# A change to a kernel

A Trainium2 kernel in raw Bass for eight cores. Each change is traced through the code before it is run; then its result is given, and at the end why.

## The inputs

From the reference program:

~~~python
D_MODEL = 1024
BATCH = 4
SEQ = 8192
DEPTH = 1
MIX_WIDTH = D_MODEL
POOL_WIDTH = MIX_WIDTH // 2
POOL_WINDOWS = (2, 4, 8, 16)
N_POOL_GROUPS = len(POOL_WINDOWS)
POOL_GROUP_DIM = POOL_WIDTH // N_POOL_GROUPS
ATTN_WIDTH = MIX_WIDTH - POOL_WIDTH
HEAD_DIM = 64
N_HEADS = ATTN_WIDTH // HEAD_DIM
DILATED_PATTERNS = ((128, 1), (512, 4), (2048, 16))
BLOCK = 128
N_BUCKETS = 32
MAX_DISTANCE = 2048
D_FF = 4 * D_MODEL
NORM_EPS = 1e-6
NEG_INF = -1e30
def setup_inputs(seed: int = 0) -> dict:
    key = jax.random.key(seed)
    ks = jax.random.split(key, 12)
    f32 = jnp.float32
    nrm = lambda k, shape, scale: jax.random.normal(k, shape, f32) * scale
    return {
        "x": nrm(ks[0], (BATCH, SEQ, D_MODEL), 1.0),
        "mix_norm_g": 1.0 + nrm(ks[1], (D_MODEL,), 0.02),
        "w_in": nrm(ks[2], (D_MODEL, POOL_WIDTH + 3 * ATTN_WIDTH), D_MODEL ** -0.5),
        "pool_w": nrm(ks[3], (N_POOL_GROUPS, POOL_GROUP_DIM, POOL_GROUP_DIM), POOL_GROUP_DIM ** -0.5),
        "pool_scale": 1.0 + nrm(ks[4], (POOL_WIDTH,), 0.02),
        "q_norm_g": 1.0 + nrm(ks[5], (HEAD_DIM,), 0.02),
        "k_norm_g": 1.0 + nrm(ks[6], (HEAD_DIM,), 0.02),
        "rel_bias": nrm(ks[7], (N_BUCKETS, N_HEADS), 0.1),
        "w_out": nrm(ks[8], (MIX_WIDTH, D_MODEL), MIX_WIDTH ** -0.5),
        "mlp_norm_g": 1.0 + nrm(ks[9], (D_MODEL,), 0.02),
        "w_up": nrm(ks[10], (D_MODEL, D_FF), D_MODEL ** -0.5),
        "w_down": nrm(ks[11], (D_FF, D_MODEL), D_FF ** -0.5),
    }
~~~

## The kernel

This version passes the check below. Parts that the changes do not touch are left out, as marked.

~~~python
import math
import numpy as np
import concourse.bass as bass
import concourse.mybir as mybir
from concourse.bass_utils import run_bass_kernel_spmd
F32 = mybir.dt.float32
BF16 = mybir.dt.bfloat16
ALU = mybir.AluOpType
AF = mybir.ActivationFunctionType
NCORES = 8
D = 1024
SEQ = 8192
NOWN = 4096
CH = 2048
NCTX = 3 * CH
NBLK = NCTX // 512
DFF = 4096
EPS = 1e-6
NEG = -30000.0
DILS = (1, 4, 16)
POOLW = (2, 4, 8, 16)
NW = 12
def _bucket(n):
    if n < 16:
        return n
    d_f = np.float32(max(n, 1))
    val = np.log(d_f / np.float32(16)) / np.float32(math.log(2048 / 16)) * np.float32(16)
    return min(16 + int(np.int32(val)), 31)
def _bias_consts():
    oh = np.zeros((32, 6 * 256), np.float32)
    mk = np.zeros((8, 6 * 256), np.float32)
    for p, dil in enumerate(DILS):
        for which in (0, 1):
            pw = p * 2 + which
            for at in range(256):
                m = 255 - at
                d = m - 127
                valid = (m <= 254) and ((d <= 0) if which == 0 else (d >= 0))
                if valid:
                    dist = (128 + d) if which == 0 else d
                    oh[_bucket(dist * dil), pw * 256 + at] = 1.0
                else:
                    mk[:, pw * 256 + at] = NEG
    return oh, mk
def _host_consts(half):
    oh, mk = _bias_consts()
    invc = np.zeros((128, 64), np.float32)
    for g, w in enumerate(POOLW):
        for r in range(4):
            for il in range(4):
                invc[:, g * 16 + r * 4 + il] = 1.0 / (min(4 * il + r + 1, w) if half == 0 else w)
    hv = np.full((128, 64), 1.0 if half == 1 else 0.0, np.float32)
    return dict(c_oh=oh, c_mk=mk, c_id=np.eye(128, dtype=np.float32), c_invc=invc, c_hv=hv)
class Plan:
    def __init__(self):
        self.steps = []
        self.total = {}
        self.n = {}
        self.banks = list(range(8))
        self.zs = []
        self.ev_end = {}
        self.open = set()
    def count(self, name):
        i = self.n.get(name, 0)
        self.n[name] = i + 1
        return i
    def bump(self, sem, by=1):
        v = self.total.get(sem, 0)
        self.total[sem] = v + by
        return v
    def bank(self, b=None):
        if b is None:
            b = next(x for x in self.banks if x not in self.open)
        self.banks.remove(b)
        self.banks.append(b)
        return b, self.bump("mb%d" % b)
    def add(self, kind, **k):
        k["kind"] = kind
        self.steps.append(k)
        return k
    def join(self, names):
        self.steps.append(dict(kind="JOIN", totals={n: self.total[n] for n in names if n in self.total}))
def x_load(P, b):
    if b:
        P.bump("x_ld%d" % (b % 3), 32)
    P.add("XL", b=b, free_mm=P.n.get("mm_end%d" % (b - 3), 0))
def x_square(P, b, s, eng):
    P.add("XQ", b=b, s=s, eng=eng, n=P.bump("x_sq_" + eng))
def x_sum(P, b, sq):
    bank, use = P.bank()
    P.bump("x_on")
    P.bump("x_rs")
    P.add("XO", b=b, bank=bank, use=use, sq=sq, free=P.ev_end.get(b - 2))
def x_column(P, b):
    P.bump("x_dg")
    P.bump("x_rt")
    P.add("XT", b=b)
def w_load(P, what):
    P.add("WL", what=what, mm=P.total.get("mm", 0))
def w_fold(P, what, kts):
    for kt in kts:
        P.add("WF", what=what, kt=kt, n=P.bump("ws_" + what))
POOL_GROUPS = (1, 2, 2, 3, 5, 4, 6, 4, 5, 6, 7, 8, 9, 11, 10, 12)
POOL_PAIRS = (1, 1, 1, 2, 3, 2, 3, 2, 3, 3, 3, 3, 5, 6, 5, 6)
def vs_buffer(b):
    return b % 2 if b < 8 else 0
def proj_group(P, pend, b, what, e):
    own = b >= 4
    bank, use = P.bank(e if b == 0 and what == "k" else None)
    mm = P.bump("mm")
    k = dict(b=b, what=what, e=e, bank=bank, use=use, mm=mm)
    P.ev_end[b] = (bank, use)
    if what in ("q", "k"):
        k.update(z=P.count("z"), zn=P.bump("z_mul_" + what), raw_free=P.zs[-4] if len(P.zs) >= 4 else None)
        P.zs.append((what, k["zn"]))
    elif what == "u":
        if own and e == 0:
            P.bump("u_carry")
    if what == "v":
        k["vs_free"] = P.total.get("vst%d" % vs_buffer(b), 0)
    P.add("G", **k)
    if what in ("q", "k"):
        pend.append([1, lambda: square_qk(P, k)])
        pend.append([2 if P.n.get("pairs") else 3, lambda: finish_qk(P, k)])
    elif what == "v" and e == 3:
        vb = vs_buffer(b)
        P.bump("vst%d" % vb, 16)
        uses = [(s["bank"], s["use"]) for s in P.steps if s["kind"] == "G" and s["b"] == b and s["what"] == "v"]
        P.add("VS", b=b, vb=vb, uses=uses)
    elif what == "u" and e == 3 and own:
        uses = [(s["bank"], s["use"]) for s in P.steps if s["kind"] == "G" and s["b"] == b and s["what"] == "u"]
        late = POOL_PAIRS if P.n.get("pairs") else POOL_GROUPS
        at = iter(late)
        pend.append([next(at), lambda: window_a(P, b, 0, uses)])
        pend.append([next(at), lambda: window_b(P, b, 0, 0)])
        pend.append([next(at), lambda: window_b(P, b, 0, 1)])
        for g in range(2):
            pend.append([next(at), lambda g=g: pool_out(P, b, g)])
            pend.append([next(at), lambda g=g: pool_mix(P, b, g)])
        pend.append([next(at), lambda: window_a(P, b, 1, uses)])
        for o in range(4):
            pend.append([next(at), lambda o=o: window_b(P, b, 1, o)])
        for g in range(2, 4):
            pend.append([next(at), lambda g=g: pool_out(P, b, g)])
            pend.append([next(at), lambda g=g: pool_mix(P, b, g)])
def square_qk(P, k):
    P.bump("z_sq")
    P.add("ZQ", z=k["z"], bank=k["bank"], use=k["use"])
def finish_qk(P, k):
    z = k["z"]
    bank, use = P.bank()
    P.bump("k_bones")
    P.bump("k_rs")
    P.bump("zst%d" % (z % 5), 16)
    P.add("ZB", z=z, zn=k["zn"], bank=bank, use=use, what=k["what"], e=k["e"], b=k["b"], rs_free=P.zs[z - 2] if z >= 2 else None)
def window_a(P, b, half, uses):
    P.add("WA", b=b, half=half, uses=uses, at=P.bump("w_a", 2), free_wb=P.total.get("w_b", 0), free_up=P.total.get("u_pool", 0))
def window_b(P, b, half, o):
    P.add("WB", b=b, half=half, o=o, at=P.bump("w_b"), w_a=P.total["w_a"], free_up=P.total.get("u_pool", 0))
def pool_out(P, b, g):
    edge = b == 4
    k = dict(b=b, g=g, edge=edge, i=P.bump("u_pool"), w_a=P.total["w_a"], w_b=P.total["w_b"])
    if edge:
        k["edge_n"] = P.bump("u_edge", 2)
    P.add("UP", **k)
def pool_mix(P, b, g):
    bank, use = P.bank()
    i = P.bump("u_mm")
    P.bump("ust%d" % (i % 2), 16)
    P.add("UM", b=b, g=g, i=i, bank=bank, use=use)
def tick(pend):
    for d in pend:
        d[0] -= 1
    while True:
        due = [d for d in pend if d[0] <= 0]
        if not due:
            return
        d = due[0]
        pend.remove(d)
        d[1]()
OWN_ORDER = "u0 q0 u1 u2 q1 u3 v0 q2 v1 q3 v2 k0 v3 k1 k2 k3".split()
HALO_ORDER = "k0 v0 k1 v1 k2 v2 k3 v3".split()
LAST_ORDER = "q0 k0 v0 q1 k1 v1 q2 k2 v2 q3 k3 v3 u0 u1 u2 u3".split()
FIRST_ORDER = "k0 k1 k2 k3 v0 v1 v2 v3".split()
def block_thunks(P, pend, b, sq_next):
    order = LAST_ORDER if b >= 7 else OWN_ORDER if b >= 4 else (["u0", "u1", "u2", "u3"] if b == 3 else []) + (HALO_ORDER if b else FIRST_ORDER)
    n = len(order)
    at = {}
    def put(frac, f):
        at.setdefault(min(n - 1, int(n * frac)), []).append(f)
    if b + 2 < NBLK and b:
        put(0, lambda: x_load(P, b + 2))
    if b == 0:
        put(0.4, lambda: w_fold(P, "v", range(8)))
    if b in (1, 2):
        what = "uq"[b - 1]
        put(0, lambda: w_load(P, what))
        for s in range(4):
            put(0.55 + 0.12 * s, lambda s=s: w_fold(P, what, (2 * s, 2 * s + 1)))
    if b + 1 < NBLK:
        for s in range(4):
            put(0.25 + 0.1 * s, lambda s=s: x_square(P, b + 1, s, sq_next))
        put(0.75, lambda: x_sum(P, b + 1, sq_next))
        put(0.9, lambda: x_column(P, b + 1))
    def thunk(i):
        proj_group(P, pend, b, order[i][0], int(order[i][1]))
        for f in at.get(i, ()):
            f()
        if not P.n.get("pairs"):
            tick(pend)
        if i == n - 1:
            P.n["mm_end%d" % b] = P.total["mm"]
    return [lambda i=i: thunk(i) for i in range(n)]
def table_first(P):
    uses = [P.bank() for _ in range(3)]
    P.bump("f_mm", 3)
    P.bump("fd_st", 16)
    P.add("TF", uses=uses)
def table_load(P, pw):
    P.bump("hk_ld%d" % pw, 16)
    P.add("TH", pw=pw)
def table_exp(P, pw, hg):
    P.bump("t_exp")
    P.add("TM", pw=pw, hg=hg)
def convert(P):
    i = P.count("conv")
    P.bump("conv_o" if i < 2 else "conv_u" if i < 10 else "conv_d%d" % (i - 10), 16)
    P.add("CONV", i=i)
def unit_list():
    units = [(2, -1, [(2 * i, 0), (2 * i + 1, 0)]) for i in range(8)]
    for g in range(4):
        units += [(0, g, [(0, 4 * g), (0, 4 * g + 1)]), (0, g, [(0, 4 * g + 2), (0, 4 * g + 3)])]
        units += [(1, g, [(0, g), (1, g)]), (1, g, [(2, g), (3, g)])]
    return units
UNITS = unit_list()
def pair_loads(P, c, j):
# ... lines 237 to 239 left out
    for hh in range(2):
        H = 2 * pi + hh
# ... lines 242 to 245 left out
    for g in range(-1, 4):
        fr = first + 8 + 4 * (min(g + 1, 3) + 1)
        out.append((fr if pi else 0, "VL1", dict(c=c, j=j, g=g, use=pi, free=fr if pi else 0)))
    return out
def emit_load(P, kind, k):
    if kind == "KL":
# ... lines 252 to 263 left out
PROJ_SEMS = ("x_ld0 x_ld1 x_ld2 x_sq_act x_sq_pool x_on x_rs x_dg x_rt mm u_carry u_pool u_edge u_mm ust0 ust1 w_a w_b "
             "z_sq k_bones k_rs z_mul_q z_mul_k zst0 zst1 zst2 zst3 zst4 vst0 vst1").split()
def attention(P, pend, loads, fill, conv_at):
    n = 2 * 8 * 24
    fill = list(fill)
    for idx in range(0, n + 2, 2):
        for i in ((idx, idx + 1) if idx < n else ()):
# ... lines 271 to 295 left out
                    def ex(H=H, j=j, c=c, g=g, on=on):
                        y = P.bump("o_ex")
                        P.bump("y_mul")
                        P.bump("yst%d" % (y % 2), 16)
                        P.add("OY", pair=H // 2, j=j, c=c, g=g, y=y, on=on)
# ... lines 301 to 307 left out
def spread(fill, start, end):
    return [(start + int((end - start) * i / len(fill)), f) for i, f in enumerate(fill)]
def mlp_items():
    items = [("o", 0, m, 0) for m in range(8)] + [("n", 0, 0, 0)] + [("-", 0, 0, 0)] * 8
    for B in range(8):
        items += [("u", B, f, 0) for f in range(32)]
        for gi in range(32):
            items.append(("d", B, gi // 4, gi % 4))
            if B < 7:
                if gi < 16 and gi % 2 == 0:
                    items.append(("o", B + 1, gi // 2, 0))
                if gi == 20:
                    items.append(("n", B + 1, 0, 0))
    return items
ITEMS = mlp_items()
TILES = [it for it in ITEMS if it[0] in "oud"]
TILE_AT = {it: w for w, it in enumerate(TILES)}
def load_weight(P):
    w = P.count("lw")
    if w < len(TILES):
        P.bump("wr%d" % (w % NW), 16)
        P.add("LW", wt=w, tile=TILES[w])
def first_weights(P):
    for _ in range(NW):
        load_weight(P)
def load_mix(P, B):
    P.bump("mix_ld", 16)
    P.add("LM", B=B, stores={n: P.total[n] for n in ("ust0", "ust1", "yst0", "yst1")},
          free=TILE_AT[("o", B - 1, 7, 0)] + 1 if B else 0)
def load_resid(P, B):
    P.bump("xr_ld%d" % (B % 2), 16)
    P.add("XR", B=B)
def mlp_item(P, it):
    what, B, m, q = it
# ... lines 342 to 344 left out
        bank, use = P.bank()
# ... lines 346 to 353 left out
        bank, use = P.bank()
# ... lines 355 to 357 left out
        bank, use = P.bank()
# ... lines 359 to 368 left out
        bank, use = P.d_bank
# ... lines 370 to 376 left out
def make_plan():
    P = Plan()
# ... lines 379 to 382 left out
    for s in range(4):
        x_square(P, 0, s, "act")
        w_fold(P, "k", (2 * s, 2 * s + 1))
    P.add("GJ")
    P.banks = [4, 5, 6, 7, 0, 1, 2, 3]
    x_sum(P, 0, "act")
    x_column(P, 0)
    for b in range(4):
        for i, t in enumerate(block_thunks(P, pend, b, "act")):
            t()
            if b == 3 and i == 8:
                table_first(P)
    tab = [lambda pw=pw: table_load(P, pw) for pw in range(6)]
    tab += [lambda pw=pw, hg=hg: table_exp(P, pw, hg) for pw in range(6) for hg in range(2)]
    loads = [ld for c in (1, 2) for j in range(4) for ld in pair_loads(P, c, j)]
    for b in range(4, 8):
        for i, t in enumerate(block_thunks(P, pend, b, "act" if b < 7 else "pool")):
            t()
            if tab and i % 2 == 1:
# ... lines 402 to 409 left out
    def kv_end():
        P.n["kv_end"] = 1
    def early():
        P.add("EARLY", mm=P.total["mm"], x_on=P.total["x_on"])
        first_weights(P)
        load_resid(P, 0)
    def joined():
        P.join(PROJ_SEMS)
        load_mix(P, 0)
# ... lines 419 to 421 left out
    P.banks = [b for b in P.banks if b < 2]
    P.n["pairs"] = 1
    items = [lambda it=it: mlp_item(P, it) for it in ITEMS]
    cut = ITEMS.index(("u", 3, 20, 0))
    fill = spread(proj[6:], 0, 160)
    fill += [(154, kv_end), (155, early), (186, joined)] + spread(items[:cut], 190, 386)
    fill.sort(key=lambda x: x[0])
    attention(P, pend, loads, fill, tuple(range(4, 144, 14)) + (206, 222, 238))
    P.banks += [2, 3]
    for t in items[cut:]:
        t()
    return P
def build():
    nc = bass.Bass("TRN2", target_bir_lowering=False)
    def din(name, shape, dt=F32):
        return nc.dram_tensor(name, list(shape), dt, kind="ExternalInput").ap()
    xT = din("xT", [NBLK, 128, 8 * 512])
    g_mix = din("mix_norm_g", [128, 8])
    w_in = din("w_in", [4, 128, 8 * 512])
    pool_w = din("pool_w", [4, 128, 128])
    pool_scale = din("pool_scale", [128, 4])
    q_norm_g = din("q_norm_g", [128, 1])
    k_norm_g = din("k_norm_g", [128, 1])
    rel_bias = din("rel_bias", [32, 8])
    w_out = din("w_out", [2, 128, 4096])
    g_mlp = din("mlp_norm_g", [128, 8])
    w_up = din("w_up", [8, 128, 4096])
    w_down = din("w_down", [8, 128, 4096])
    c_oh = din("c_oh", [32, 1536])
    c_mk = din("c_mk", [8, 1536])
    c_id = din("c_id", [128, 128])
    c_invc = din("c_invc", [128, 64])
    c_hv = din("c_hv", [128, 64])
    out = nc.dram_tensor("out", [8, 8, 128, 512], F32, kind="ExternalOutput").ap()
    wo_bf = nc.dram_tensor("wo_bf", [2, 128, 4096], BF16).ap()
    wup_bf = nc.dram_tensor("wup_bf", [8, 128, 4096], BF16).ap()
    wdn_bf = nc.dram_tensor("wdn_bf", [8, 128, 4096], BF16).ap()
    fd = nc.dram_tensor("fd", [8, 1536], F32).ap()
    ksc = nc.dram_tensor("ksc", [4, 128, NCTX], BF16).ap()
    qsc = nc.dram_tensor("qsc", [4, 128, NOWN], BF16).ap()
    vsc = nc.dram_tensor("vsc", [4, NCTX, 192], BF16).ap()
    mixs = nc.dram_tensor("mixs", [8, 128, NOWN], BF16).ap()
    def sb(name, shape, dt):
        return nc.alloc_sbuf_tensor(name, list(shape), dt)
    ARENA = 210432
    arena = sb("arena", [128, ARENA // 2], BF16)
    bones = sb("bones", [128, 128], BF16)
    onesm = sb("onesm", [128, 128], BF16)
    poolw = sb("poolw", [128, 512], BF16)
    small = sb("small", [128, 120], F32)
    hvb = sb("hvb", [128, 64], BF16)
    ps = nc.alloc_psum_tensor("ps", [128, 8 * 512], F32)
    def bank(i):
        return ps[:, i * 512:(i + 1) * 512]
    class Carver:
        def __init__(self, at=0):
            self.at = at
        def take(self, nbytes, dt=BF16):
            a = arena[:, self.at // 2:(self.at + nbytes) // 2]
            self.at += nbytes
            assert self.at <= ARENA, self.at
            return a if dt == BF16 else a.bitcast(F32)
    invc = small[:, 0:64]
    pscale = small[:, 64:68]
# ... lines 486 to 494 left out
    A = Carver()
# ... lines 496 to 513 left out
    C_END = A.at
    tabs = A.take(12288)
    tabv = tabs.rearrange("p (n w q) -> p n w q", n=24, w=2)
    mark = A.at
    Kr = [A.take(8192).rearrange("p (w t) -> p w t", w=2) for _ in range(2)]
    qr = [A.take(4096) for _ in range(2)]
    X2 = A.take(32 * 384).rearrange("p (w n d) -> p w n d", w=2, n=16)
    X1 = A.take(37 * 384).rearrange("p (n d) -> p n d", n=37)
    PTr = [A.take(1024) for _ in range(4)]
    PT = [A.take(1024) for _ in range(4)]
    num = A.take(8192, F32)
    rden = A.take(8192, F32)
    ys = [A.take(1024) for _ in range(2)]
    T = Carver(mark)
    ohs = T.take(6144, F32)[0:32, :]
    mks = T.take(6144, F32)[0:8, :]
    fs = T.take(6144, F32)[0:8, :]
    rb = T.take(32, F32)[0:32, :]
    wst = [T.take(16384, F32).rearrange("p (k e) -> p k e", k=8) for _ in range(2)]
    vs.append(T.take(6144).rearrange("p (j r d) -> p j r d", j=4, r=4))
    T.at = mark + 26656
    hk = [T.take(4096, F32).rearrange("p (h q) -> p h q", h=8) for _ in range(6)]
    C = Carver()
    cT = C.take(8192).rearrange("p (k t) -> p k t", k=8)
    wring = [C.take(2048).rearrange("p (k c) -> p k c", k=8) for _ in range(NW)]
    assert C.at == 32768
    hT = [C.take(16384, F32).rearrange("p (m t) -> p m t", m=8) for _ in range(2)]
    ffT = C.take(32768).rearrange("p (f t) -> p f t", f=32)
    mixb = C.take(8192).rearrange("p (k t) -> p k t", k=8)
    rl = [C.take(2048, F32) for _ in range(2)]
    rstc = C.take(2048, F32)
    assert C.at <= C_END, C.at
    class Once:
        def __init__(self, e):
            self.e = e
            self.passed = {}
        def wait_ge(self, sem, value):
            if self.passed.get(sem.name, 0) < value:
                self.passed[sem.name] = value
                self.e.wait_ge(sem, value)
    P = make_plan()
    names = sorted(set(P.total) | {"ld_act", "ld_pool", "g_mix", "idn", "eps", "gq", "hvc", "v_ones", "xp0", "xp1", "xp2", "xp3",
                                   "wl_k0", "wl_k1", "wl_k2", "wl_k3", "wl_v0", "wl_v1", "wl_v2", "wl_v3", "wl_u", "wl_q", "q_zero"})
    S = {n: nc.alloc_semaphore(name=n) for n in names}
    def r4(ap):
        return ap.rearrange("p (r a) -> p r a", r=4)
    def qcols(t, p, r, n):
        if p == 0:
            v = t.rearrange("p (b r a) -> p b r a", b=4, r=4)
            return v[:, n // 4, :, 32 * (n % 4):32 * (n % 4) + 32]
        if p == 1:
            return t[:, 512 * n + 128 * r:512 * n + 128 * r + 128]
        v = t.rearrange("p (b c) -> p b c", b=4)
        o = 128 * (r % 4) + r // 4
        return v[:, :, o:o + 125:4]
    def kcols(t, p, r, n):
        o = 128 * DILS[p] * n + r
        return t[:, o:o + 127 * DILS[p] + 1:DILS[p]]
    def vstat(p, r, n, wh, hh):
        n = n - 1 + wh
        if p == 2:
            t = X2[:, wh, r, :]
        else:
            t = X1[:, n + 1, :] if p == 0 else X1[:, 17 + 4 * (n + 1) + r, :]
        return t[:, 64 * hh:64 * hh + 128]
    def pe(e):
        ew = Once(e)
        ew.wait_ge(S["eps"], 5)
        for k in P.steps:
# ... lines 583 to 617 left out
            elif kind == "ZB":
                ew.wait_ge(S["z_sq"], k["z"] + 1)
                if k["use"]:
                    ew.wait_ge(S["mb%d" % k["bank"]], k["use"])
                e.matmul(bank(k["bank"]), lhsT=bones[:], rhs=sq[k["z"] % 3], start=True, stop=True).then_inc(S["k_bones"], 1)
            elif kind == "UM":
                ew.wait_ge(S["ld_pool"], 16)
                ew.wait_ge(S["u_pool"], k["i"] + 1)
                if k["use"]:
                    ew.wait_ge(S["mb%d" % k["bank"]], k["use"])
                e.matmul(bank(k["bank"]), lhsT=poolwv[:, k["g"], :], rhs=pooled[k["i"] % 2], start=True, stop=True).then_inc(S["u_mm"], 1)
            elif kind == "TF":
                ew.wait_ge(S["ld_act"], 144)
                for i, (b, use) in enumerate(k["uses"]):
                    if use:
                        ew.wait_ge(S["mb%d" % b], use)
                    e.matmul(bank(b)[0:8, :], lhsT=rb, rhs=ohs[:, i * 512:(i + 1) * 512], start=True, stop=True).then_inc(S["f_mm"], 1)
            elif kind == "S":
                i, H, hh, p, bk = k["i"], k["H"], k["hh"], k["p"], k["bank"]
                pi = H // 2
                if k["use"]:
                    ew.wait_ge(S["mb%d" % bk], k["use"])
                ew.wait_ge(S["kl%d" % (pi % 2)], 16 * (pi // 2 + 1))
                ew.wait_ge(S["ql%d" % hh], 16 * (pi + 1))
                K, q = Kr[pi % 2], qr[hh]
                for b, (r, n) in enumerate(k["blocks"]):
                    for wh in range(2):
                        kn = n - 1 + wh
                        kt = K[:, 1, :] if kn >= 0 else K[:, 0, :]
# ... lines 647 to 650 left out
                        o = bank(bk)[:, c0:c0 + 128]
                        t = e.matmul(o if p == 1 else r4(o), lhsT=lhsT, rhs=rhs, start=True, stop=True)
                t.then_inc(S["sc"], 1)
            elif kind == "PV":
# ... lines 655 to 664 left out
                if k["sums"]:
                    for b4 in range(4):
                        ew.wait_ge(S["mb%d" % (4 + b4)], k["sums"][b4])
                for b, (r, n) in enumerate(k["blocks"]):
                    for wh in range(2):
                        c0 = b * 256 + wh * 128
                        lhsT = vstat(p, r, n, wh, hh)
                        if p == 2:
                            for b4 in range(4):
# ... lines 674 to 678 left out
                                t = e.matmul(bank(4 + b4)[:, o:o + 125:4], lhsT=lhsT, rhs=pt[:, c0 + 32 * b4:c0 + 32 * b4 + 32],
                                             start=first, stop=False, skip_group_check=True)
                        elif p == 0:
                            o = r4(bank(4 + n // 4))[:, :, 32 * (n % 4):32 * (n % 4) + 32]
                            t = e.matmul(o, lhsT=lhsT, rhs=r4(pt[:, c0:c0 + 128]), start=False, stop=False, skip_group_check=True)
                        else:
                            t = e.matmul(bank(4 + n)[:, 128 * r:128 * r + 128], lhsT=lhsT, rhs=pt[:, c0:c0 + 128],
                                         start=False, stop=s % 4 == 3 and b == 1 and wh == 1, skip_group_check=True)
                t.then_inc(S["pv"], 1)
            elif kind == "CO":
# ... lines 689 to 720 left out
    def act(e):
        ew = Once(e)
# ... lines 723 to 728 left out
        e.dma_start(out=gmlp, in_=g_mlp).then_inc(S["ld_act"], 16)
        e.dma_start(out=rb, in_=rel_bias).then_inc(S["ld_act"], 16)
        e.dma_start(out=ohs[:, 0:768], in_=c_oh[:, 0:768]).then_inc(S["ld_act"], 16)
        e.dma_start(out=ohs[:, 768:1536], in_=c_oh[:, 768:1536]).then_inc(S["ld_act"], 16)
        e.dma_start(out=mks, in_=c_mk).then_inc(S["ld_act"], 16)
        ew.wait_ge(S["eps"], 5)
        for k in P.steps:
# ... lines 736 to 766 left out
                e.activation(out=rsqk[z % 2], in_=rsqk[z % 2], func=AF.Exp, scale=-0.5).then_inc(S["k_rs"], 1)
            elif kind == "UM":
                i = k["i"]
                ew.wait_ge(S["u_mm"], i + 1)
                if i >= 2:
                    ew.wait_ge(S["ust%d" % (i % 2)], 16 * (i // 2))
                e.activation(out=us[i % 2], in_=bank(k["bank"]), func=AF.Copy, scale=pscale[:, k["g"]:k["g"] + 1]).then_inc(S["mb%d" % k["bank"]], 1)
            elif kind == "TM":
                pw, hg = k["pw"], k["hg"]
                p, wh = pw // 2, pw % 2
                ew.wait_ge(S["hk_ld%d" % pw], 16)
                dst = tabv[:, p * 8 + hg * 4:p * 8 + hg * 4 + 4, wh, :]
                src = hk[pw][:, hg * 4:hg * 4 + 4, :]
                if p == 0:
                    dst = dst.rearrange("p h (r a) -> p h r a", r=4)
                    src = bass.AP(src.tensor, src.offset + 127, [list(src.ap[0]), [128, 4], [-1, 4], [-4, 32]])
                else:
                    src = bass.AP(src.tensor, src.offset + 127, [list(src.ap[0]), [128, 4], [-1, 128]])
                e.activation(out=dst, in_=src, func=AF.Exp).then_inc(S["t_exp"], 1)
            elif kind == "S":
                i, b = k["i"], k["bank"]
                ew.wait_ge(S["sc"], i + 1)
                if i >= 4:
                    ew.wait_ge(S["p_mul"], i - 3)
                e.activation(out=PTr[i % 4], in_=bank(b), func=AF.Exp).then_inc(S["mb%d" % b], 1)
            elif kind == "ON":
                H, hh, g = k["H"], k["hh"], k["g"]
                ew.wait_ge(S["pv"], k["i"] + 1)
                if k["pair"]:
                    ew.wait_ge(S["y_mul"], 4 * (k["pair"] - 1) + g + 1)
# ... lines 797 to 822 left out
    def dve(e):
        ew = Once(e)
# ... lines 825 to 832 left out
        for k in P.steps:
# ... lines 834 to 842 left out
            elif kind == "XT":
# ... lines 844 to 848 left out
                e.tensor_tensor(out=diag, in0=rstd[b % 2].rearrange("p (e t) -> p e t", e=4),
                                in1=bass.AP(identf.tensor, identf.offset, [list(identf.ap[0]), [0, 4], [1, 128]]),
                                op=ALU.mult).then_inc(S["x_dg"], 1)
                ew.wait_ge(S["x_dg"], b + 1)
                e.tensor_reduce(out=rtok[b % 2], in_=diag, op=ALU.add, axis=mybir.AxisListType.X).then_inc(S["x_rt"], 1)
            elif kind == "G":
                b, what, ei, bk = k["b"], k["what"], k["e"], k["bank"]
                if what != "v":
                    ew.wait_ge(S["x_rs"], b + 1)
                    ew.wait_ge(S["mm"], k["mm"] + 1)
                if what == "u":
                    if ei == 0 and b >= 4:
                        if b > 4:
                            ew.wait_ge(S["u_pool"], 4 * (b - 4))
                        e.tensor_copy(out=ub[:, :, :, 0:4], in_=ub[:, :, :, 128:132]).then_inc(S["u_carry"], 1)
                    if b >= 4:
                        ew.wait_ge(S["u_carry"], b - 3)
                        e.tensor_tensor(out=ub[:, ei, :, 4:132], in0=r4(bank(bk)), in1=r4(rstd[b % 2]), op=ALU.mult).then_inc(S["mb%d" % bk], 1)
                    else:
                        e.tensor_tensor(out=ub[:, ei, :, 128:132], in0=bank(bk)[:, 0:16].rearrange("p (r c) -> p r c", r=4),
                                        in1=r4(rstd[b % 2])[:, :, 124:128], op=ALU.mult).then_inc(S["mb%d" % bk], 1)
                elif what == "v":
                    ew.wait_ge(S["x_rt"], b + 1)
                    ew.wait_ge(S["mm"], k["mm"] + 1)
                    vb = vs_buffer(b)
                    if k["vs_free"]:
                        ew.wait_ge(S["vst%d" % vb], k["vs_free"])
                    if ei == 0 and b < 2:
                        ew.wait_ge(S["hvc"], 16)
                        hva = bass.AP(hvt.tensor, hvt.offset, [list(hvt.ap[0]), [0, 4], [0, 4], [1, 64]])
                        e.tensor_copy(out=vs[vb][:, :, :, 64:128], in_=hva).then_inc(S["v_ones"], 1)
                    elif ei == 0 and b in (4, 5):
# ... lines 881 to 901 left out
            elif kind == "WA":
                g0 = 2 * k["half"]
                for (bk, use) in k["uses"]:
                    ew.wait_ge(S["mb%d" % bk], use + 1)
                if k["free_up"]:
# ... lines 907 to 912 left out
            elif kind == "UP":
                i, g, b = k["i"], k["g"], k["b"]
                src = (l1[:, 0], l2[:, 1], l1[:, 0], l2[:, 1])[g]
                dst = r4(pooled[i % 2])
                ew.wait_ge(S["w_b"], k["w_b"])
                ew.wait_ge(S["w_a"], k["w_a"])
                if i >= 2:
                    ew.wait_ge(S["u_mm"], i - 1)
                t = e.scalar_tensor_tensor(out=dst, in0=src[:, :, 4:132], scalar=1.0 / POOLW[g], in1=ub[:, g, :, 4:132],
                                           op0=ALU.mult, op1=ALU.subtract)
                if not k["edge"]:
                    t.then_inc(S["u_pool"], 1)
                else:
                    t.then_inc(S["u_edge"], 1)
                    ew.wait_ge(S["u_edge"], k["edge_n"] + 1)
                    e.tensor_tensor(out=t16.rearrange("p (r c) -> p r c", r=4), in0=src[:, :, 4:8],
                                    in1=invc[:, g * 16:(g + 1) * 16].rearrange("p (r c) -> p r c", r=4),
                                    op=ALU.mult).then_inc(S["u_edge"], 1)
                    ew.wait_ge(S["u_edge"], k["edge_n"] + 2)
                    e.tensor_tensor(out=dst[:, :, 0:4], in0=t16.rearrange("p (r c) -> p r c", r=4), in1=ub[:, g, :, 4:8],
                                    op=ALU.subtract).then_inc(S["u_pool"], 1)
            elif kind == "TF":
                for i, (b, use) in enumerate(k["uses"]):
                    ew.wait_ge(S["f_mm"], i + 1)
                    e.tensor_tensor(out=fs[:, i * 512:(i + 1) * 512], in0=bank(b)[0:8, :],
                                    in1=mks[:, i * 512:(i + 1) * 512], op=ALU.add).then_inc(S["mb%d" % b], 1)
            elif kind == "TM" and k["pw"] == 0 and k["hg"] == 1:
                ew.wait_ge(S["fd_st"], 16)
                e.memset(qr[0][64:128, :], 0.0).then_inc(S["q_zero"], 1)
                e.memset(qr[1][0:64, :], 0.0).then_inc(S["q_zero"], 1)
            elif kind == "S":
                i = k["i"]
                tab = tabs[:, (k["p"] * 8 + k["H"] % 8) * 256:(k["p"] * 8 + k["H"] % 8 + 1) * 256]
                ew.wait_ge(S["mb%d" % k["bank"]], k["use"] + 1)
                if i >= 4:
                    ew.wait_ge(S["pv"], i - 3)
                e.tensor_tensor(out=PT[i % 4].rearrange("p (a b) -> p a b", a=2),
                                in0=PTr[i % 4].rearrange("p (a b) -> p a b", a=2),
                                in1=bass.AP(tab.tensor, tab.offset, [list(tab.ap[0]), [0, 2], [1, 256]]),
                                op=ALU.mult).then_inc(S["p_mul"], 1)
            elif kind == "ON":
# ... lines 954 to 963 left out
                e.tensor_tensor(out=h, in0=bank(k["bank"]), in1=h, op=ALU.add).then_inc(S["mb%d" % k["bank"]], 1)
# ... lines 965 to 979 left out
                    e.tensor_tensor(out=h, in0=bank(k["bank"]), in1=h, op=ALU.add).then_inc(S["mb%d" % k["bank"]], 1)
    def pool(e):
        ew = Once(e)
# ... lines 983 to 1049 left out
    def sp(e):
        ew = Once(e)
        for what in "kv":
# ... lines 1053 to 1055 left out
        for k in P.steps:
            kind = k["kind"]
            if kind == "WL":
                what = k["what"]
                ew.wait_ge(S["ws_" + ("k" if what == "u" else "v")], 8)
                ew.wait_ge(S["mm"], k["mm"])
                e.dma_start(out=wst["uq".index(what)].rearrange("p k e -> p (k e)"),
                            in_=w_in["uqkv".index(what)]).then_inc(S["wl_" + what], 16)
            elif kind == "VS":
                b = k["b"]
                for (bk, use) in k["uses"]:
                    ew.wait_ge(S["mb%d" % bk], use + 1)
                ew.wait_ge(S["v_ones"], min(b + 1, 2) if b < 4 else min(b - 1, 4))
                dst = vsc[:, b * 512:(b + 1) * 512, :].rearrange("j (i r) d -> i j (r d)", r=4)
                e.dma_start(out=dst, in_=vs[k["vb"]].rearrange("p j r d -> p j (r d)")).then_inc(S["vst%d" % k["vb"]], 16)
            elif kind == "ZB":
                z, b, j = k["z"], k["b"], k["e"]
                ew.wait_ge(S["z_mul_" + k["what"]], k["zn"] + 1)
                dst = ksc[j, :, b * 512:(b + 1) * 512] if k["what"] == "k" else qsc[j, :, (b - 4) * 512:(b - 3) * 512]
                e.dma_start(out=dst, in_=zs[z % 5]).then_inc(S["zst%d" % (z % 5)], 16)
            elif kind == "UM":
                i, b = k["i"], k["b"]
                ew.wait_ge(S["mb%d" % k["bank"]], k["use"] + 1)
                e.dma_start(out=mixs[k["g"], :, (b - 4) * 512:(b - 3) * 512], in_=us[i % 2]).then_inc(S["ust%d" % (i % 2)], 16)
            elif kind == "TF":
                for b, use in k["uses"]:
                    ew.wait_ge(S["mb%d" % b], use + 1)
                e.dma_start(out=fd, in_=fs).then_inc(S["fd_st"], 16)
            elif kind == "TH":
                pw = k["pw"]
                ew.wait_ge(S["fd_st"], 16)
                ew.wait_ge(S["ws_u"], 8)
                ew.wait_ge(S["ws_q"], 8)
                e.dma_start(out=hk[pw], in_=bass.AP(fd.tensor, pw * 256 + 1, [[1, 128], [1536, 8], [1, 128]])).then_inc(S["hk_ld%d" % pw], 16)
            elif kind == "KL":
                c, j, slot = k["c"], k["j"], k["slot"]
                ew.wait_ge(S["t_exp"], 12)
                for n, v in k["stores"].items():
                    ew.wait_ge(S[n], v)
                if k["free"]:
                    ew.wait_ge(S["sc"], k["free"])
                e.dma_start(out=Kr[slot], in_=ksc[j, :, (c - 1) * CH:(c + 1) * CH].rearrange("p (w t) -> p w t", w=2)).then_inc(S["kl%d" % slot], 16)
            elif kind == "QL":
                c, j, hh = k["c"], k["j"], k["hh"]
                ew.wait_ge(S["t_exp"], 12)
                ew.wait_ge(S["q_zero"], 2)
# ... lines 1102 to 1107 left out
            elif kind == "VL2":
# ... lines 1109 to 1113 left out
                for w in range(2):
                    src = vsc[j, (c - 1 + w) * CH:(c + w) * CH, :].rearrange("(i n) d -> i n d", n=16)
                    e.dma_start(out=X2[:, w], in_=src).then_inc(S["vl2"], 16)
            elif kind == "VL1":
                c, j, g = k["c"], k["j"], k["g"]
# ... lines 1119 to 1123 left out
                n0, nt = (4 * g, 4) if g >= 0 else (-1, 1)
                src = vsc[j, c * CH + 128 * n0:c * CH + 128 * (n0 + nt), :].rearrange("(n i) d -> i n d", i=128)
                e.dma_start(out=X1[:, n0 + 1:n0 + 1 + nt, :], in_=src).then_inc(S["vl1_%d" % (g + 1)], 16)
                e.dma_start(out=X1[:, 17 + 4 * (g + 1):21 + 4 * (g + 1), :],
                            in_=vsc[j, t0:t0 + 512, :].rearrange("(i r) d -> i r d", r=4)).then_inc(S["vl1_%d" % (g + 1)], 16)
# ... lines 1129 to 1145 left out
            elif kind == "XR":
                B = k["B"]
# ... lines 1148 to 1151 left out
            elif kind == "LW":
# ... lines 1153 to 1155 left out
                if what == "o":
                    ew.wait_ge(S["conv_o"], 32)
                    src = wo_bf[m // 4].rearrange("a b -> (a b)")[(m % 4) * 131072:(m % 4 + 1) * 131072]
                elif what == "u":
                    ew.wait_ge(S["conv_u"], 128)
                    src = wup_bf[m // 4].rearrange("a b -> (a b)")[(m % 4) * 131072:(m % 4 + 1) * 131072]
                else:
                    ew.wait_ge(S["conv_d%d" % m], 16)
                    src = wdn_bf[m].rearrange("a b -> (a b)")[q * 131072:(q + 1) * 131072]
                e.dma_start(out=wring[w % NW], in_=src.rearrange("(p k c) -> p k c", p=128, k=8)).then_inc(S["wr%d" % (w % NW)], 16)
            elif kind == "CD":
                if k["q"] == 3:
# ... lines 1168 to 1173 left out
    with nc.allow_non_contiguous_dma(reason="small constant loads"), nc.Block() as block:
        block.tensor(pe)
        block.scalar(act)
        block.vector(dve)
        block.gpsimd(pool)
        block.sync(sp)
    return nc
_NC_CACHE = {}
def kernel(x, mix_norm_g, w_in, pool_w, pool_scale, q_norm_g, k_norm_g, rel_bias,
           w_out, mlp_norm_g, w_up, w_down):
    f = lambda a: np.ascontiguousarray(np.asarray(a), dtype=np.float32)
    x = f(x)
    wi = f(f(w_in).reshape(8, 128, 4, 512).transpose(2, 1, 0, 3)).reshape(4, 128, 4096)
    wu = f(f(w_up).reshape(8, 128, 32, 128).transpose(2, 1, 0, 3)).reshape(8, 128, 4096)
    wd = f(f(w_down).reshape(4, 8, 128, 8, 128).transpose(3, 0, 2, 1, 4)).reshape(8, 128, 4096)
    wo = f(f(w_out).reshape(8, 128, 8, 128).transpose(2, 1, 0, 3)).reshape(2, 128, 4096)
    qg = f(q_norm_g)
# ... lines 1191 to 1219 left out
~~~

## The check

Each version is built for the chip and then run in the instruction-level simulator with its race detector on. The run must end, and the outputs must be finite and agree with the reference within bounds. A version can fail by a data race, a semaphore race, a deadlock, NaN or inf, wrong values, a read of memory that it has not written, or a refusal by the build. The simulator fills memory that was never written with NaN and refuses most reads of bytes that still belong to an earlier tile. The race detector takes semaphore waits and drains, with what follows from them, as order. Queue order serves between TensorE's matmuls and transposes, except in the row-tile case below; on another engine it does not order a compute instruction's write after an earlier compute instruction's read, whatever the distance. It also counts as data races, when nothing orders them, two engines on one PSUM bank and 32-partition quadrant, reads included; two matmuls from different row tiles of one tiling mode into one bank and quadrant; and two Pool instructions in which different Q7 cores both read or both write the same 16 partitions, the cores being counted from each operand's start partition. A wait on an engine's compute instruction covers its earlier compute instructions. Most reads of SBUF or PSUM bytes last written under another tensor's name are refused, padding included.

## Change 1, to the kernel above

~~~diff
--- before.py
+++ after.py
@@ -28,7 +28,7 @@
     return min(16 + int(np.int32(val)), 31)
 def _bias_consts():
     oh = np.zeros((32, 6 * 256), np.float32)
-    mk = np.zeros((8, 6 * 256), np.float32)
+    mk = np.zeros((6 * 256,), np.float32)
     for p, dil in enumerate(DILS):
         for which in (0, 1):
             pw = p * 2 + which
@@ -40,8 +40,8 @@
                     dist = (128 + d) if which == 0 else d
                     oh[_bucket(dist * dil), pw * 256 + at] = 1.0
                 else:
-                    mk[:, pw * 256 + at] = NEG
-    return oh, mk
+                    mk[pw * 256 + at] = NEG
+    return oh, np.ascontiguousarray(mk.reshape(12, 128).T)
 def _host_consts(half):
     oh, mk = _bias_consts()
     invc = np.zeros((128, 64), np.float32)
@@ -101,7 +101,7 @@
     for kt in kts:
         P.add("WF", what=what, kt=kt, n=P.bump("ws_" + what))
 POOL_GROUPS = (1, 2, 2, 3, 5, 4, 6, 4, 5, 6, 7, 8, 9, 11, 10, 12)
-POOL_PAIRS = (1, 1, 1, 2, 3, 2, 3, 2, 3, 3, 3, 3, 5, 6, 5, 6)
+POOL_PAIRS = (1, 1, 1, 2, 4, 2, 4, 2, 3, 3, 3, 3, 6, 8, 6, 8)
 def vs_buffer(b):
     return b % 2 if b < 8 else 0
 def proj_group(P, pend, b, what, e):
@@ -114,8 +114,11 @@
         k.update(z=P.count("z"), zn=P.bump("z_mul_" + what), raw_free=P.zs[-4] if len(P.zs) >= 4 else None)
         P.zs.append((what, k["zn"]))
     elif what == "u":
+        if b == 3:
+            P.halo_u = (bank, use)
         if own and e == 0:
             P.bump("u_carry")
+            k["halo_u"] = P.halo_u
     if what == "v":
         k["vs_free"] = P.total.get("vst%d" % vs_buffer(b), 0)
     P.add("G", **k)
@@ -183,7 +186,7 @@
 LAST_ORDER = "q0 k0 v0 q1 k1 v1 q2 k2 v2 q3 k3 v3 u0 u1 u2 u3".split()
 FIRST_ORDER = "k0 k1 k2 k3 v0 v1 v2 v3".split()
 def block_thunks(P, pend, b, sq_next):
-    order = LAST_ORDER if b >= 7 else OWN_ORDER if b >= 4 else (["u0", "u1", "u2", "u3"] if b == 3 else []) + (HALO_ORDER if b else FIRST_ORDER)
+    order = LAST_ORDER if b >= 7 else OWN_ORDER if b >= 4 else (HALO_ORDER if b else FIRST_ORDER) + (["u0", "u1", "u2", "u3"] if b == 3 else [])
     n = len(order)
     at = {}
     def put(frac, f):
@@ -193,10 +196,11 @@
     if b == 0:
         put(0.4, lambda: w_fold(P, "v", range(8)))
     if b in (1, 2):
-        what = "uq"[b - 1]
-        put(0, lambda: w_load(P, what))
+        put(0.3, lambda: w_load(P, "uq"[b - 1]))
+    if b == 3:
         for s in range(4):
-            put(0.55 + 0.12 * s, lambda s=s: w_fold(P, what, (2 * s, 2 * s + 1)))
+            put(0.2 + 0.1 * s, lambda s=s: w_fold(P, "u", (2 * s, 2 * s + 1)))
+            put(0.6 + 0.1 * s, lambda s=s: w_fold(P, "q", (2 * s, 2 * s + 1)))
     if b + 1 < NBLK:
         for s in range(4):
             put(0.25 + 0.1 * s, lambda s=s: x_square(P, b + 1, s, sq_next))
@@ -212,10 +216,10 @@
             P.n["mm_end%d" % b] = P.total["mm"]
     return [lambda i=i: thunk(i) for i in range(n)]
 def table_first(P):
-    uses = [P.bank() for _ in range(3)]
-    P.bump("f_mm", 3)
+    bank, use = P.bank()
+    P.bump("f_mm")
     P.bump("fd_st", 16)
-    P.add("TF", uses=uses)
+    P.add("TF", bank=bank, use=use)
 def table_load(P, pw):
     P.bump("hk_ld%d" % pw, 16)
     P.add("TH", pw=pw)
@@ -448,7 +452,7 @@
     w_up = din("w_up", [8, 128, 4096])
     w_down = din("w_down", [8, 128, 4096])
     c_oh = din("c_oh", [32, 1536])
-    c_mk = din("c_mk", [8, 1536])
+    c_mk = din("c_mk", [128, 12])
     c_id = din("c_id", [128, 128])
     c_invc = din("c_invc", [128, 64])
     c_hv = din("c_hv", [128, 64])
@@ -456,7 +460,7 @@
     wo_bf = nc.dram_tensor("wo_bf", [2, 128, 4096], BF16).ap()
     wup_bf = nc.dram_tensor("wup_bf", [8, 128, 4096], BF16).ap()
     wdn_bf = nc.dram_tensor("wdn_bf", [8, 128, 4096], BF16).ap()
-    fd = nc.dram_tensor("fd", [8, 1536], F32).ap()
+    fd = nc.dram_tensor("fd", [1536, 8], F32).ap()
     ksc = nc.dram_tensor("ksc", [4, 128, NCTX], BF16).ap()
     qsc = nc.dram_tensor("qsc", [4, 128, NOWN], BF16).ap()
     vsc = nc.dram_tensor("vsc", [4, NCTX, 192], BF16).ap()
@@ -526,13 +530,13 @@
     ys = [A.take(1024) for _ in range(2)]
     T = Carver(mark)
     ohs = T.take(6144, F32)[0:32, :]
-    mks = T.take(6144, F32)[0:8, :]
-    fs = T.take(6144, F32)[0:8, :]
+    mks = T.take(6144, F32)[:, 0:12]
+    fs = T.take(6144, F32)[:, 0:96]
     rb = T.take(32, F32)[0:32, :]
     wst = [T.take(16384, F32).rearrange("p (k e) -> p k e", k=8) for _ in range(2)]
     vs.append(T.take(6144).rearrange("p (j r d) -> p j r d", j=4, r=4))
     T.at = mark + 26656
-    hk = [T.take(4096, F32).rearrange("p (h q) -> p h q", h=8) for _ in range(6)]
+    hk = [T.take(4096, F32).rearrange("p (q h) -> p q h", h=8) for _ in range(6)]
     C = Carver()
     cT = C.take(8192).rearrange("p (k t) -> p k t", k=8)
     wring = [C.take(2048).rearrange("p (k c) -> p k c", k=8) for _ in range(NW)]
@@ -628,10 +632,11 @@
                 e.matmul(bank(k["bank"]), lhsT=poolwv[:, k["g"], :], rhs=pooled[k["i"] % 2], start=True, stop=True).then_inc(S["u_mm"], 1)
             elif kind == "TF":
                 ew.wait_ge(S["ld_act"], 144)
-                for i, (b, use) in enumerate(k["uses"]):
-                    if use:
-                        ew.wait_ge(S["mb%d" % b], use)
-                    e.matmul(bank(b)[0:8, :], lhsT=rb, rhs=ohs[:, i * 512:(i + 1) * 512], start=True, stop=True).then_inc(S["f_mm"], 1)
+                if k["use"]:
+                    ew.wait_ge(S["mb%d" % k["bank"]], k["use"])
+                for i in range(12):
+                    t = e.matmul(bank(k["bank"])[:, 8 * i:8 * i + 8], lhsT=ohs[:, i * 128:(i + 1) * 128], rhs=rb, start=True, stop=True)
+                t.then_inc(S["f_mm"], 1)
             elif kind == "S":
                 i, H, hh, p, bk = k["i"], k["H"], k["hh"], k["p"], k["bank"]
                 pi = H // 2
@@ -776,12 +781,13 @@
                 p, wh = pw // 2, pw % 2
                 ew.wait_ge(S["hk_ld%d" % pw], 16)
                 dst = tabv[:, p * 8 + hg * 4:p * 8 + hg * 4 + 4, wh, :]
-                src = hk[pw][:, hg * 4:hg * 4 + 4, :]
+                src = hk[pw]
+                at = src.offset + 127 * 8 + hg * 4
                 if p == 0:
                     dst = dst.rearrange("p h (r a) -> p h r a", r=4)
-                    src = bass.AP(src.tensor, src.offset + 127, [list(src.ap[0]), [128, 4], [-1, 4], [-4, 32]])
+                    src = bass.AP(src.tensor, at, [list(src.ap[0]), [1, 4], [-8, 4], [-32, 32]])
                 else:
-                    src = bass.AP(src.tensor, src.offset + 127, [list(src.ap[0]), [128, 4], [-1, 128]])
+                    src = bass.AP(src.tensor, at, [list(src.ap[0]), [1, 4], [-8, 128]])
                 e.activation(out=dst, in_=src, func=AF.Exp).then_inc(S["t_exp"], 1)
             elif kind == "S":
                 i, b = k["i"], k["bank"]
@@ -860,6 +866,8 @@
                     if ei == 0 and b >= 4:
                         if b > 4:
                             ew.wait_ge(S["u_pool"], 4 * (b - 4))
+                        else:
+                            ew.wait_ge(S["mb%d" % k["halo_u"][0]], k["halo_u"][1] + 1)
                         e.tensor_copy(out=ub[:, :, :, 0:4], in_=ub[:, :, :, 128:132]).then_inc(S["u_carry"], 1)
                     if b >= 4:
                         ew.wait_ge(S["u_carry"], b - 3)
@@ -932,10 +940,10 @@
                     e.tensor_tensor(out=dst[:, :, 0:4], in0=t16.rearrange("p (r c) -> p r c", r=4), in1=ub[:, g, :, 4:8],
                                     op=ALU.subtract).then_inc(S["u_pool"], 1)
             elif kind == "TF":
-                for i, (b, use) in enumerate(k["uses"]):
-                    ew.wait_ge(S["f_mm"], i + 1)
-                    e.tensor_tensor(out=fs[:, i * 512:(i + 1) * 512], in0=bank(b)[0:8, :],
-                                    in1=mks[:, i * 512:(i + 1) * 512], op=ALU.add).then_inc(S["mb%d" % b], 1)
+                ew.wait_ge(S["f_mm"], 1)
+                e.tensor_tensor(out=fs.rearrange("p (i h) -> p i h", h=8), in0=bank(k["bank"])[:, 0:96].rearrange("p (i h) -> p i h", h=8),
+                                in1=bass.AP(mks.tensor, mks.offset, [list(mks.ap[0]), [1, 12], [0, 8]]),
+                                op=ALU.add).then_inc(S["mb%d" % k["bank"]], 1)
             elif kind == "TM" and k["pw"] == 0 and k["hg"] == 1:
                 ew.wait_ge(S["fd_st"], 16)
                 e.memset(qr[0][64:128, :], 0.0).then_inc(S["q_zero"], 1)
@@ -1078,15 +1086,14 @@
                 ew.wait_ge(S["mb%d" % k["bank"]], k["use"] + 1)
                 e.dma_start(out=mixs[k["g"], :, (b - 4) * 512:(b - 3) * 512], in_=us[i % 2]).then_inc(S["ust%d" % (i % 2)], 16)
             elif kind == "TF":
-                for b, use in k["uses"]:
-                    ew.wait_ge(S["mb%d" % b], use + 1)
-                e.dma_start(out=fd, in_=fs).then_inc(S["fd_st"], 16)
+                ew.wait_ge(S["mb%d" % k["bank"]], k["use"] + 1)
+                e.dma_start(out=fd.rearrange("(i p) h -> p i h", p=128), in_=fs.rearrange("p (i h) -> p i h", h=8)).then_inc(S["fd_st"], 16)
             elif kind == "TH":
                 pw = k["pw"]
                 ew.wait_ge(S["fd_st"], 16)
                 ew.wait_ge(S["ws_u"], 8)
                 ew.wait_ge(S["ws_q"], 8)
-                e.dma_start(out=hk[pw], in_=bass.AP(fd.tensor, pw * 256 + 1, [[1, 128], [1536, 8], [1, 128]])).then_inc(S["hk_ld%d" % pw], 16)
+                e.dma_start(out=hk[pw].rearrange("p q h -> p (q h)"), in_=bass.AP(fd.tensor, (pw * 256 + 1) * 8, [[8, 128], [1, 1024]])).then_inc(S["hk_ld%d" % pw], 16)
             elif kind == "KL":
                 c, j, slot = k["c"], k["j"], k["slot"]
                 ew.wait_ge(S["t_exp"], 12)
~~~

### Trace

1. The hunks, in order.
- `_bias_consts`: `mk` becomes a vector of 1536, returned as [128, 12].
- `POOL_PAIRS`: six delays grow.
- `proj_group`: records `P.halo_u` for block 3 and puts it on the u0 step of own blocks.
- `block_thunks`: u0..u3 move to the end of block 3; the loads of u and q move to 0.3 of blocks 1 and 2; all u and q folds move into block 3.
- `table_first`: one bank instead of three; `f_mm` rises by 1.
- `c_mk` is [128, 12], `fd` is [1536, 8], `mks`, `fs` and `hk` get new views.
- PE, DVE and SP branches of TF, ACT's TM, and SP's TH follow the new layout.
- DVE's G for u at block 4 gains a wait on `mb` of the halo bank.

2. Mask constant. `mk.reshape(12, 128).T` gives [p, i] = mk[128i + p]. `e.dma_start(out=mks, in_=c_mk)` now joins [128, 12] to [128, 12]; it still adds 16 to `ld_act`. The old mask was identical across the 8 heads, so one value for all heads is enough.

3. Pool delays. The order of pushes is WA0, WB, WB, UP0, UM0, UP1, UM1, WA1, four WB, UP2, UM2, UP3, UM3. The due ticks are now 1,1,1 / 2,4,2,4 / 2 / 3,3,3,3 / 6,8,6,8. By tick: WA0, WB, WB; then UP0, UP1, WA1; then four WB; then UM0, UM1; then UP2, UP3; then UM2, UM3. Is `pooled[i % 2]` free? UP2 waits `u_mm` ≥ 1, and UM0 was emitted two ticks earlier, so no cycle. `pool_mix` numbers by its own bump, so UM i pairs with UP i. WA1 and its WBs take `free_up` after UP0 and UP1.

4. Does the longer delay collide with the next block's `ew.wait_ge(S["u_pool"], 4 * (b - 4))`? In `LAST_ORDER` the next u0 comes 13 groups after u3. 58 groups are spread over 160 positions, about 2.76 each, so roughly 35 positions or 17 pair steps. UP3 is due after 6. The last group falls at int(160·57/58) = 157; eight ticks of two positions end near 172 to 174, before `joined` at 186, which records `ust0` and `ust1`. The tick itself lies in omitted `attention` lines, but the margin is a dozen positions.

5. Weight loads. In block 1, index int(8·0.3) = 2 emits WL u; SP waits `ws_k` ≥ 8, then the current `mm`. In block 2 WL q waits `ws_v` ≥ 8; v was folded in block 0 at index 3. Both waits point to earlier steps. The two loads target `wst[0]` and `wst[1]`.

6. Folds. Block 3 has n = 12. The u folds land at int(2.4), int(3.6), int(4.8), int(6.0) = 2, 3, 4, 6; the q folds at 7, 8, 9, 10. The group u0 is now at index 8, so all eight u folds are emitted first; the q folds precede block 4's q0. The PE wait on the folds is among the omitted lines and is not altered. Float rounding of 0.2 + 0.3 could move the last u fold to 5 at worst, still below 8.

7. Does anything overwrite `wst` before the later folds? `hk` starts at mark+26656, inside `wst` (18464 to 51232). TH still waits `ws_u` ≥ 8 and `ws_q` ≥ 8. The memsets of `qr` (mark+16384 to +24576) cover part of `wst[0]`, the u buffer, and wait only on `fd_st`. DVE has by then evicted block 3's u groups after `mm`, whose matmuls consume the folded u weights; the chain fold, matmul, `mm`, DVE orders it.

8. Block 3's u now runs late. DVE reads `rstd[1]`; block 5's statistics overwrite it. `x_sum(P, 5)` takes `free=P.ev_end.get(3)`, and `P.ev_end[b]` is set by every group, so it now names u3. That wait covers DVE's earlier evictions of the block as well. `mm_end3` is taken at i = 11, after u3, so the reuse of x's slot by block 6 follows too.

9. Halo carry. u3 of block 3 writes `ub[:, 3, :, 128:132]` and increments `mb`. The next group emitted is block 4's u0, whose `tensor_copy` reads 128:132 of all four. Formerly eight further groups lay between; now the pair is almost adjacent, and the Trainium skill warns that DVE's drain does not make a same-engine read-after-write safe. The added wait is `mb` of u3's bank ≥ use + 1, an increment carried by u3's own write; it covers u0..u2, earlier on DVE. `halo_u` goes into `k` before `P.add("G", **k)`, and block 3 has set it. The overwrite of 128:132 then waits `u_carry` ≥ 1.

10. TF on PE. `lhsT` is [32, 128] of `ohs`, `rhs` is `rb` [32, 8], and the output is [128, 8] at column 8i, i = 0..11, 96 columns of one bank. Does `start=True` twelve times destroy earlier columns? The Trainium skill's PSUM page says it clears bits, not data, and nothing here accumulates across matmuls. Operands are fp32 as before, all at row 0. The increment sits on the last matmul, and PE writes land in issue order. `ld_act` ≥ 144 covers `ohs`, `rb` and `mks`.

11. TF on DVE. `f_mm` ≥ 1 is the only increment. in0 is [128, 12, 8] from PSUM, in1 `[1, 12], [0, 8]` from `mks`, out `fs` as [128, 12, 8]; one PSUM input, fp32. All 96 `fs` columns are written. `mks` data is covered through PE's wait. SP waits `mb` use + 1 and stores `fs[p, i, h]` to row 128i + p of `fd`; rows 0..1535 are all written.

12. TH. Partition k reads 1024 floats from row 256·pw + 1 + k. The last element is row 256·pw + 1 + 127 + 127 = 256·pw + 255, which is 1535 for pw = 5, in bounds. So hk[k, q, h] = F[256·pw + 1 + k + q, h], the old value with axes swapped. Size is 4096 bytes as before.

13. TM. Start is 127·8 + 4·hg; steps are 1 for h, and −8 over 128 positions (or −8 over 4 and −32 over 32 for p = 0). Lowest offset is 1016 + 4·hg − 1016 = 4·hg, highest 1016 + 7 = 1023. For p = 0, 3·8 + 31·32 = 1016 again. It matches the old q = 127 − r − 4a. The pattern stays in the tile and has the same dimension count as its predecessor.

14. Fewer banks for TF shift the rotation, but every use taken from the rotation carries its own `use` and `mb` count from `P.bank`, so waits shift with it.

15. No fault came out of the traced places. The riskiest new access is block 4's carry copy right behind block 3's u3 write, closed by `ew.wait_ge(S["mb%d" % k["halo_u"][0]], k["halo_u"][1] + 1)`; the second is the delayed pool mix, with margin before `joined`. The forecast is a pass, with some doubt left for the omitted PE and attention lines.

Verdict before the run: it passes the check (chance of passing: 88 in 100).

### Result

The version passed the check. It also gave the right result on a Trainium2 chip.

## Why change 1 passed

A near version failed with a data race:

~~~text
RaceCondition: Single-core race (core 0)
READ(arena) without proper synchronization with prior op WRITE(arena) which is DVE instruction #86, but this READ is only synchronized with DVE instructions through #84.
Prior Instruction I-16896 : DVE TensorTensor out=[dt.float32@arena_set+26416:[[52608, 128], [132, 4], [1, 4]]] in=[dt.float32@ps_set:[[4096, 128], [1, 16]], dt.float32@arena_set+17020:[[52608, 128], [128, 4], [1, 4]]] op=AluOpType.mult  update:S[mb0]++1
Current Instruction I-16898 : DVE TensorCopy out=[dt.float32@arena_set+24704:[[52608, 128], [132, 16], [1, 4]]] in=[dt.float32@arena_set+24832:[[52608, 128], [132, 16], [1, 4]]]  update:S[u_carry]++1
~~~

From that version to this one:

~~~diff
--- before.py
+++ after.py
@@ -115,6 +115,9 @@
         P.zs.append((what, k["zn"]))
     elif what == "u":
+        if b == 3:
+            P.halo_u = (bank, use)
         if own and e == 0:
             P.bump("u_carry")
+            k["halo_u"] = P.halo_u
     if what == "v":
         k["vs_free"] = P.total.get("vst%d" % vs_buffer(b), 0)
@@ -864,4 +867,6 @@
                         if b > 4:
                             ew.wait_ge(S["u_pool"], 4 * (b - 4))
+                        else:
+                            ew.wait_ge(S["mb%d" % k["halo_u"][0]], k["halo_u"][1] + 1)
                         e.tensor_copy(out=ub[:, :, :, 0:4], in_=ub[:, :, :, 128:132]).then_inc(S["u_carry"], 1)
                     if b >= 4:
~~~

The easiest place to break was the halo carry. With u0..u3 moved to the end of block 3, DVE writes `ub[:, ei, :, 128:132]` for u3, and block 4's u0 follows at once with `e.tensor_copy(out=ub[:, :, :, 0:4], in_=ub[:, :, :, 128:132])`.

The near version raced exactly there. DVE #86 writes arena+26416 with `update:S[mb0]++1`, and the copy reads from 24832. ub starts at 24704, and 24704 + 3·528 + 128 = 26416, which is u3's last four columns. The read was ordered only through #84.

The deciding rule is that queue order on DVE does not order a read after a write. It stands in the Trainium skill's VectorE page and in the message.

This version records `P.halo_u = (bank, use)`, left at u3's pair by the last trip. The new `else` branch waits for `use + 1` on that bank's `mb`, the increment carried by u3's own write, which covers u0..u2.

In the first kernel eight k and v groups lay between u3 and the copy. The protection there was likely bank reuse: PE waits on that `mb`, and DVE then waits on a later `mm` (not run).

The other moved parts hold: the u folds sit at indices 2, 3, 4 and 6, before u0 at index 8, and the table addresses stay in bounds.

The trace in hindsight. The forecast was right. Step 9 decided it: it named the carry copy behind u3's write, the VectorE rule, and the wait that closes it, and the near version's message shows that pair. The fold indices 2, 3, 4, 6 and 7 to 10, row 1535, offset 1023 and position 157 all recount. Step 4 rested on left-out `attention` and `make_plan` lines for the tick rate and the group count, and step 6 on an unprinted PE wait for the folds. The passing run shows that neither failed in this program, though it does not print the size of the margin before `joined` at 186.

To carry over. When a reordering brings a DVE producer next to its DVE consumer, check that a semaphore wait that covers the producer's write, or an explicit drain, still lies between them, since waits through intervening work may have supplied that order before.
